# A change to a kernel

A Trainium2 kernel in Tile for eight cores. Each change is traced through the code before it is run; then its result is given, and at the end why.

## The inputs

From the reference program:

~~~python
D_MODEL = 2048
BATCH = 1
SEQ = 512
DEPTH = 1
ATTN_HEADS = 8
ATTN_QK_DIM = 64
ATTN_V_DIM = 2 * ATTN_QK_DIM
ATTN_QK_WIDTH = ATTN_HEADS * 2 * ATTN_QK_DIM
ATTN_WIDTH = ATTN_HEADS * ATTN_V_DIM
Q_BLOCK = 128
MLSTM_HEADS = 4
MLSTM_QK_DIM = 128
MLSTM_V_DIM = 256
MLSTM_QK_WIDTH = MLSTM_HEADS * MLSTM_QK_DIM
MLSTM_WIDTH = MLSTM_HEADS * MLSTM_V_DIM
CONV_WIDTH = 4
CHUNK = 64
N_MEM = 256
CROSS_HEADS = 4
CROSS_HEAD_DIM = 128
CROSS_WIDTH = CROSS_HEADS * CROSS_HEAD_DIM
D_FF = 4 * D_MODEL
EPS = 1e-6
IN_WIDTHS = (ATTN_QK_WIDTH, ATTN_QK_WIDTH, ATTN_WIDTH, 2 * MLSTM_QK_WIDTH, MLSTM_WIDTH, MLSTM_WIDTH, MLSTM_HEADS, MLSTM_HEADS, D_MODEL, D_MODEL)
IN_WIDTH = sum(IN_WIDTHS)
kernel_name = "hybrid_diffattn_mlstm_gated_block"
_drawn_inputs = setup_float32
def setup_float32(seed: int = 0) -> dict:
    key = jax.random.key(0)
    ks = iter(jax.random.split(key, 40))
    f32 = jnp.float32
    def normal(shape, scale):
        return jax.random.normal(next(ks), shape, f32) * scale
    def gain(shape):
        return 1.0 + normal(shape, 0.02)
    L = DEPTH
    return {
        "x": normal((BATCH, SEQ, D_MODEL), 1.0),
        "mem": normal((BATCH, N_MEM, D_MODEL), 1.0),
        "norm_mix": gain((L, D_MODEL)),
        "w_in": normal((L, D_MODEL, IN_WIDTH), D_MODEL ** -0.5),
        "b_igate": normal((L, MLSTM_HEADS), 0.1),
        "b_fgate": jnp.broadcast_to(jnp.linspace(3.0, 6.0, MLSTM_HEADS, dtype=f32), (L, MLSTM_HEADS)) + normal((L, MLSTM_HEADS), 0.1),
        "conv_w": normal((L, CONV_WIDTH, 2 * MLSTM_QK_WIDTH), CONV_WIDTH ** -0.5),
        "conv_b": normal((L, 2 * MLSTM_QK_WIDTH), 0.02),
        "lam_q1": normal((L, ATTN_QK_DIM), 0.1),
        "lam_k1": normal((L, ATTN_QK_DIM), 0.1),
        "lam_q2": normal((L, ATTN_QK_DIM), 0.1),
        "lam_k2": normal((L, ATTN_QK_DIM), 0.1),
        "attn_norm": gain((L, ATTN_V_DIM)),
        "mlstm_norm": gain((L, MLSTM_WIDTH)),
        "w_attn_br": normal((L, ATTN_WIDTH, D_MODEL), ATTN_WIDTH ** -0.5),
        "w_mlstm_br": normal((L, MLSTM_WIDTH, D_MODEL), MLSTM_WIDTH ** -0.5),
        "w_out": normal((L, D_MODEL, D_MODEL), D_MODEL ** -0.5),
        "norm_cross": gain((L, D_MODEL)),
        "norm_mem": gain((L, D_MODEL)),
        "w_cq": normal((L, D_MODEL, CROSS_WIDTH), D_MODEL ** -0.5),
        "w_ckv": normal((L, D_MODEL, 2 * CROSS_WIDTH), D_MODEL ** -0.5),
        "w_co": normal((L, CROSS_WIDTH, D_MODEL), CROSS_WIDTH ** -0.5),
        "norm_mlp": gain((L, D_MODEL)),
        "w_up": normal((L, D_MODEL, D_FF), D_MODEL ** -0.5),
        "w_down": normal((L, D_FF, D_MODEL), D_FF ** -0.5),
        "norm_final": gain((D_MODEL,)),
    }
def setup_float32(seed=0):
    import zlib
    import numpy as np
    out = dict(_drawn_inputs(seed))
    spreads = {}
    factors = {'norm_mix': 3.127,
     'b_igate': 64.0,
     'conv_b': 8.0,
     'lam_k1': 8.0,
     'lam_q2': 8.0,
     'attn_norm': 7.312,
     'mlstm_norm': 8.0,
     'norm_cross': 8.0,
     'norm_mem': 8.0,
     'norm_mlp': 9.848,
     'norm_final': 7.45}
    for name, (base, spread) in spreads.items():
        noise = np.random.default_rng([zlib.crc32(name.encode()), seed]).standard_normal(out[name].shape)
        drawn = base * np.exp(spread * noise) if base else spread * noise
        out[name] = __import__('jax').numpy.asarray(drawn.astype(out[name].dtype))
    for name, factor in factors.items():
        out[name] = (out[name] * factor).astype(out[name].dtype)
    return out
def setup_inputs():
    return {k: jnp.asarray(v).astype(jnp.bfloat16) for k, v in setup_float32(0).items()}
~~~

## The kernel

This version passes the check below. Parts that the changes do not touch are left out, as marked.

~~~python
from contextlib import ExitStack, contextmanager
import numpy as np
import concourse.bass as bass
import concourse.tile as tile
from concourse import mybir
F = mybir.ActivationFunctionType
A = mybir.AluOpType
AX = mybir.AxisListType
BF = mybir.dt.bfloat16
FH = mybir.dt.float16
F32 = mybir.dt.float32
D, S, NK = 2048, 512, 16
# ... lines 13 to 47 left out
def kernel(tc, ins, outs):
    nc = tc.nc
    V, T, SC, P, SY = nc.vector, nc.tensor, nc.scalar, nc.gpsimd, nc.sync
    out = outs[0]
    nbt, mmt = _tables()
    nb_d = nc.inline_tensor(nbt, name="negbias_tab")
    mm_d = nc.inline_tensor(mmt, name="mmask_tab")
# ... lines 55 to 86 stand in the diff
            if not hit:
                break
            o = max(q[1] for q in hit)
        o = (o + 31) // 32 * 32
        placed.append((o, o + b, t0, t1))
        OFF[nm] = (o, b)
    PLAN_END = max(q[1] for q in placed)
    with ExitStack() as es:
        tpid = T.partition_id()
        cst = es.enter_context(tc.sbuf_pool(name="cst", bufs=1))
        big = es.enter_context(tc.sbuf_pool(name="big", bufs=1))
        pp = es.enter_context(tc.psum_pool(name="pp", bufs=1))
        PB = {"acc": 2, "sp": 2, "ml": 2, "wt": 1, "po": 1}
        cnt = {}
        def pt_(tag, shape=(128, 512), dt=F32):
            return pp.tile(list(shape), dt, name=tag, tag=tag, bufs=PB[tag])
        def acc(shape=(128, 512), dt=F32):
            return pt_("acc", shape, dt)
        def ct(shape, dt=F32, name="c"):
            return cst.tile(list(shape), dt, name=name)
        def sb(name, shape, dt, slot=None):
            return big.tile(list(shape), dt, name=name, offset=OFF[slot or name][0])
# ... lines 109 to 112 left out
        def fs():
            return rot("fs", 4, [128, 520], F32)
        def ld(t, src):
            return SY.dma_start(out=t, in_=src)
# ... lines 117 to 119 left out
        def ldk(t, src, n):
            st = t.shape[1] // n
            for q in range(n):
                ld(t[:, q * st:(q + 1) * st, :], src[:, q * st:(q + 1) * st, :])
        xr = sb("xr", [128, 4, D], BF)
# ... lines 125 to 128 left out
        SC.dma_start(out=xr[:, :, 0:512], in_=xv[:, :, 0:512])
        for i, nm in enumerate(("norm_mix", "norm_mem")):
            ld(g4[16 * i:16 * i + 16, :], ins[nm][0].rearrange("(k p) -> k p", p=128))
        SC.dma_start(out=xr[:, :, 512:1024], in_=xv[:, :, 512:1024])
        ld(xr[:, :, 1024:1536], xv[:, :, 1024:1536])
        SC.dma_start(out=xr[:, :, 1536:2048], in_=xv[:, :, 1536:2048])
        wmqk = sb("wmqk", [128, NK, 128], BF)
        wv1 = sb("wv1", [128, NK, 136], BF)
        waq = sb("waq", [128, NK, 128], BF)
        wak = sb("wak", [128, NK, 128], BF)
        wv2 = sb("wv2", [128, NK, 256], BF)
        negb = sb("negb", [128, 512], F32)
# ... lines 141 to 143 left out
        lamv = sb("lamv", [128, 4, 64], BF)
        mmask = sb("mmask", [128, 128], F32)
# ... lines 146 to 172 left out
        wga = sb("wga", [128, NK, 256], BF)
        ldk(wga, wslice(O_GA, 256), 8)
        wgm = sb("wgm", [128, NK, 256], BF)
        ldk(wgm, wslice(O_GM, 256), 8)
        xo = sb("xo", [128, 4, 256], BF)
        ld(xo[:], ins["x"][0, :, bass.ds(pid * 256, 256)].rearrange("(t p) f -> p t f", p=128))
        mbuf = sb("memb", [128, 4, D], BF)
# ... lines 180 to 184 left out
        wckv = sb("wckv", [128, NK, 128], BF)
        ldk(wckv, ins["w_ckv"][0].rearrange("(k p) n -> p k n", p=128), 4)
        wab = sb("wab", [128, 8, 256], BF)
        ldk(wab, ins["w_attn_br"][0].rearrange("(k p) n -> p k n", p=128), 2)
        wmb = sb("wmb", [128, 8, 256], BF)
        ldk(wmb, ins["w_mlstm_br"][0].rearrange("(k p) n -> p k n", p=128), 2)
        wout = sb("wout", [128, NK, 256], BF)
        ldk(wout, ins["w_out"][0].rearrange("(k p) n -> p k n", p=128), 8)
        wcq = sb("wcq", [128, 2, 512], BF)
# ... lines 194 to 202 left out
        onesf = sb("onesf", [128, 128], F32)
        V.memset(onesf[:], 1.0)
        mhalf = ct([128, 8], F32, "mhalf")
# ... lines 206 to 227 left out
        xT = sb("xT", [128, NK, 512], FH)
# ... lines 229 to 231 left out
        SC.activation(out=warm[:], in_=mhalf[:, 0:1], func=F.Copy)
        def squares(q):
            for t in range(4):
                src = xr[:, t, q * 512:(q + 1) * 512]
# ... lines 236 to 263 left out
        Rx = sb("Rx", [128, 512], F32)
# ... lines 265 to 271 left out
        tri = sb("tri", [128, 128], F32)
        lt = sb("lt", [128, 2, 64], F32)
# ... lines 274 to 281 left out
        class Plan:
# ... lines 283 to 285 left out
            def add(self, prio, gen, ready=0.0):
                t = {"g": gen, "r": ready, "p": prio, "q": None}
                self._next(t)
                self.th.append(t)
# ... lines 290 to 293 left out
            def sig(self, key, delay=0.0):
                self.ev[key] = self.end + self.lag + delay
            def rel(self, tag):
                self.slots[tag].append(self.end + self.lag)
            def run_until(self, keys):
                while not keys or not all(k in self.ev for k in keys):
                    for t in self.th:
                        while t["q"] is not None and t["q"][0] == "W" and t["q"][1] in self.ev:
                            t["r"] = max(t["r"], self.ev[t["q"][1]])
                            self._next(t)
                    self.th = [t for t in self.th if t["q"] is not None]
                    c = []
                    for n, t in enumerate(self.th):
                        kind, what = t["q"][:2]
                        if kind == "E":
                            c.append((max(t["r"], self.free[what]), 1, t["p"], n, t))
                        elif kind == "A" and self.slots[what]:
                            c.append((max(t["r"], min(self.slots[what])), 0, t["p"], n, t))
                    if not c:
                        assert not keys and not self.th, (keys, [(t["p"], t["q"]) for t in self.th])
                        break
                    s0, kind, _, _, t0 = min(c)
                    if kind == 0:
                        tag = t0["q"][1]
                        self.slots[tag].remove(min(self.slots[tag]))
                        t0["r"] = s0
                        self._next(t0)
                        continue
                    e = t0["q"][1]
# ... lines 323 to 335 stand in the diff
        def W(key):
            return ("W", key)
        def Q(tag):
            return ("A", tag)
        def PE(c):
            return ("E", "PE", c)
        def mm(n, cnt=1):
            return PE(cnt * max(0.03, n * 0.000513))
        def DV(n, k=0.00104):
            return ("E", "DVE", 0.07 + n * k)
# ... lines 346 to 353 stand in the diff
        @contextmanager
        def exchange(dests):
            with tc.collective(replica_groups=G8, shared_outs=[d[:] for d in dests], sems=len(dests)) as cc:
                for d, s in zip(dests, cc.sems):
                    sem_of[id(d)] = s
                def send(dst, src, pat=AG, kind="repeat"):
                    sm = sem_of[id(dst)]
                    inc = cc.remote_dma_broadcast_einops(dst[:], src, remote_sem=sm, **{kind: pat})
                    cc.wait_inc(sm, inc, acquire=[dst[:]])
                yield send
        def gemm_g(ps, wt, c0, n0=0, n=512):
            for k0 in range(0, NK, 4):
                yield mm(n, 4)
                for k in range(k0, k0 + 4):
                    T.matmul(ps[:], lhsT=wt[:, k, c0:c0 + 128], rhs=xT[:, k, n0:n0 + n], start=(k == 0), stop=(k == NK - 1))
        def gemm_t(ps, wt, t, n):
            for k0 in range(0, NK, 4):
                yield mm(n, 4)
                for k in range(k0, k0 + 4):
                    T.matmul(ps[:], lhsT=xT[:, k, t * 128:(t + 1) * 128], rhs=wt[:, k, :], start=(k == 0), stop=(k == NK - 1))
        def bcast_g(cols, n, pb):
            yield PE(0.27 * n)
            for t in range(n):
                T.matmul(pb[:, t * 128:(t + 1) * 128], lhsT=cols[:, t:t + 1].to_broadcast([128, 128]), rhs=identf[:], start=True, stop=True)
        qkA = sb("qkA", [128, 8, 512], FH)
        attA = sb("attA", [128, 8, 512], FH)
        hmA = sb("hmA", [128, 8, 512], FH)
        ssA = ct([128, 8, 4], F32, "ssA")
        vm1 = sb("vm1", [128, 4, 129], FH)
        gz = ct([128, 4, 8], F32, "gz")
        va = sb("va", [128, 4, 128], FH)
        tho = sb("tho", [128, 4, 128], FH)
        qT = sb("qT", [128, 512], FH)
        kT = sb("kT", [128, 512], FH)
        Mx = sb("Mx", [128, 512], F32)
        acol = ct([128, 4], F32, "acol")
        Em = ct([128, 4], F32, "Em")
        hf = sb("hf", [128, 4, 128], FH)
        attf = sb("attf", [128, 512], F32)
        sqa = sb("sqa", [128, 512], BF)
        xoT = ct([128, 2, 512], BF, "xoT")
        tgs, yA, s1A, cqA, coA, x2A = {}, {}, {}, {}, {}, {}
# ... lines 396 to 436 left out
        def conv_g():
            yield Q("acc")
            ps = acc()
            yield W("x")
            yield from gemm_g(ps, wmqk, 0)
            sig("mqk_gemm")
            yield W("Rx")
# ... lines 444 to 447 left out
            V.tensor_mul(u[:, 3:515], ps[:], Rx[:])
            rel("acc")
            yield Q("ml")
            pcv = pt_("ml")
            yield mm(512, 4)
            for j in range(4):
                T.matmul(pcv[:], lhsT=cds[j][:], rhs=u[:, j:j + 512], start=(j == 0), stop=(j == 3))
            th = fs()[:].bitcast(FH)[:, 0:512]
            yield AC(512)
            SC.activation(out=th, in_=pcv[:], func=F.Tanh, scale=0.5, bias=hcb[:])
            yield DV(128)
            V.tensor_scalar_add(out=th, in0=th, scalar1=1.0)
            mqk = sb("mqk", [128, 512], FH)
            yield DV(570)
            V.scalar_tensor_tensor(out=mqk[:], in0=pcv[:], scalar=cols[:, 0:1], in1=th, op0=A.add, op1=A.mult)
# ... lines 463 to 469 stand in the diff
            for t in range(4):
                yield Q("sp")
                pv = pt_("sp", (128, 136))
                yield from gemm_t(pv, wv1, t, 136)
                S_.fork(0.5, v1e_g(t, pv))
            for t in range(4):
# ... lines 476 to 481 left out
            yield AC(1900)
            SC.activation(out=la[:], in_=gif[:, 1, :], func=F.Abs)
            SC.activation(out=la[:], in_=la[:], func=F.Exp, scale=-1.0)
            SC.activation(out=la[:], in_=la[:], func=F.Ln, bias=1.0)
# ... lines 486 to 490 left out
            V.tensor_tensor_scan(out=lx[:, 1:4], data0=onesf[:, 0:3], data1=lf[:, 0:3], initial=0.0, op0=A.mult, op1=A.add)
# ... lines 492 to 533 left out
        def mE_g():
            yield W("Mx")
            for t in range(4):
# ... lines 537 to 541 left out
                ee = rot("ee", 4, [128, 512], F32)
# ... lines 543 to 549 left out
        def mlstm_g():
            yield W("qk")
            pts = []
            for t in range(4):
# ... lines 554 to 561 left out
                pt = rot("pt", 4, [128, 512], FH)
# ... lines 563 to 565 left out
                pts.append(pt)
            yield W("vm1")
            yield W("Em")
            yield Q("ml")
            yield Q("ml")
            pn = [pt_("ml", (128, 2, 129)) for _ in range(2)]
            yield mm(129, 10)
            for jt in range(4):
                for t in range(jt + 1):
                    T.matmul(pn[jt // 2][:, jt % 2, :], lhsT=pts[t][:, (jt - t) * 128:(jt - t + 1) * 128], rhs=vm1[:, t, :], start=(t == 0), stop=(t == jt))
            rden = ct([128, 4], F32, "rden")
            yield AC(60)
            for h in range(2):
                SC.activation(out=rden[:, 2 * h:2 * h + 2].unsqueeze(2), in_=pn[h][:, :, 128:129], func=F.Abs)
            yield DV(190)
            V.tensor_max(rden[:], rden[:], Em[:])
            V.reciprocal(rden[:], rden[:])
            ssm = ct([128, 4], F32, "ssm")
            yield AC(1400)
            for jt in range(4):
                jm = rot("jm", 2, [128, 128], F32)
# ... lines 587 to 593 stand in the diff
            rel("ml")
            rel("ml")
            sig("hf")
        def hm_g():
            yield W("hf")
            for t in range(4):
                yield W(f"tho{t}")
            hg = sb("hg", [128, 4, 128], FH)
            yield DV(512)
            V.scalar_tensor_tensor(out=hg[:], in0=tho[:], scalar=1.0, in1=hf[:], op0=A.add, op1=A.mult)
            yield W("ss")
            ssp = ct([128, 4], F32, "ssp")
            yield DV(20)
            V.tensor_reduce(out=ssp[:], in_=ssA[:, bass.ds((vpid // 2) * 2, 2), :].rearrange("p a b -> p b a"), axis=AX.X, op=A.add)
            rm = yield from rsq_g(ssp[:], 4, 1.0 / 256, "rm")
            yield Q("ml")
            tp = pt_("ml", (128, 512), FH)
            for jt in range(4):
                yield DV(30)
                V.tensor_scalar_mul(out=hg[:, jt, :], in0=hg[:, jt, :], scalar1=rm[:, jt:jt + 1])
            yield mm(128, 4)
            for jt in range(4):
                T.transpose(tp[:, 128 * jt:128 * jt + 128], hg[:, jt, :], identh[:])
            hmT = sb("hmT", [128, 512], FH)
            yield DV(330)
            V.tensor_scalar_mul(out=hmT[:], in0=tp[:], scalar1=gml[:])
# ... lines 620 to 626 stand in the diff
                yield W(f"a{key}go")
                yield Q("acc")
                ps = acc()
                yield from gemm_g(ps, wt, 0)
                S_.fork(0.5, aqke_g(ps, key))
        def aqke_g(ps, key):
            yield W("Rx")
            yield DV(512)
            if key == "q":
                V.scalar_tensor_tensor(out=qT[:], in0=ps[:], scalar=-0.125, in1=Rx[:], op0=A.mult, op1=A.mult)
            else:
                V.tensor_mul(kT[:], ps[:], Rx[:])
            rel("acc")
            sig(key)
        def v2_g():
            yield W("v2go")
            for t in range(4):
                tag = ("acc", "po")[t % 2]
                yield Q(tag)
                pv = pt_(tag, (128, 256))
                yield from gemm_t(pv, wv2, t, 256)
# ... lines 648 to 659 left out
        def attS_g(i, m):
# ... lines 661 to 665 left out
                sp = pt_("sp")
# ... lines 667 to 678 left out
                dd = rot("dd", 4, [128, 128], FH)
# ... lines 680 to 689 left out
        def attW_g():
# ... lines 691 to 710 left out
            po = pt_("po")
            yield mm(128, 10)
            for i in range(4):
                for b in range(i + 1):
                    T.matmul(po[:, 128 * i:128 * i + 128], lhsT=va[:, b, :], rhs=wTs[i][:, b * 128:(b + 1) * 128], start=(b == 0), stop=(b == i))
            yield AC(512)
            SC.activation(out=sqa[:], in_=po[:], func=F.Square)
            S_.fork(1, attf_g(po))
            yield Q("sp")
            pss = pt_("sp", (128, 4))
            yield PE(0.1)
            for t in range(4):
                T.matmul(pss[:, t:t + 1], lhsT=sqa[:, 128 * t:128 * t + 128], rhs=onesb[:, 0:1], start=True, stop=True)
            ra = yield from rsq_g(pss[:], 4, 1.0 / 128, "ra")
            rel("sp")
            yield Q("sp")
            pb = pt_("sp")
            yield from bcast_g(ra, 4, pb)
            attT = sb("attT", [128, 512], FH)
            yield W("attf")
            yield DV(560)
            V.scalar_tensor_tensor(out=attT[:], in0=pb[:], scalar=gat[:], in1=attf[:], op0=A.mult, op1=A.mult)
# ... lines 733 to 739 stand in the diff
            rel("po")
            sig("attf")
        mss = ct([128, 2, 2], F32, "mss")
        def memsq_g():
            yield W("memgo")
            for t in range(2):
                for q in range(2):
                    jmm = sb("jmm", [128, 1024], BF)
                    yield AC(1000)
                    SC.activation(out=jmm[:], in_=memr[:, t, 1024 * q:1024 * q + 1024], func=F.Square, accum_out=mss[:, t, q:q + 1])
            ms2 = ct([128, 2], F32, "ms2")
            yield DV(10)
            V.tensor_reduce(out=ms2[:], in_=mss[:], axis=AX.X, op=A.add)
            rmem = yield from rsq_g(ms2[:], 2, 1.0 / D, "rmem")
            yield Q("wt")
            pbm = pt_("wt", (128, 256))
            yield from bcast_g(rmem, 2, pbm)
            Rm = sb("Rm", [128, 256], F32)
            yield DV(256)
            V.tensor_copy(Rm[:], pbm[:])
            rel("wt")
            for k in range(NK):
                yield W(f"mt{k}")
            yield W("ckvgo")
            yield Q("po")
            pc = pt_("po", (128, 256))
            for k0 in range(0, NK, 4):
                yield mm(256, 4)
                for k in range(k0, k0 + 4):
                    T.matmul(pc[:], lhsT=wckv[:, k, :], rhs=memT[:, k, :], start=(k == 0), stop=(k == NK - 1))
            ck = sb("ck", [128, 256], FH)
            yield DV(256)
            V.tensor_mul(ck[:], pc[:], Rm[:])
            rel("po")
# ... lines 774 to 780 stand in the diff
                yield Q("ml")
                tp = pt_("ml", (128, 256), BF)
                yield mm(128, 2)
                for t in range(2):
                    T.transpose(tp[:, t * 128:(t + 1) * 128], memr[:, t, k * 128:(k + 1) * 128], identb[:])
                if par:
                    yield DV(190)
                    V.tensor_scalar_mul(out=memT[:, k, :], in0=tp[:], scalar1=gT[:, 16 + k:17 + k])
                else:
                    yield AC(280)
                    SC.activation(out=memT[:, k, :], in_=tp[:], func=F.Copy, scale=gT[:, 16 + k:17 + k])
                rel("ml")
                sig(f"mt{k}")
        wcqh = wcq[:].bitcast(FH)
        def xo_g():
            yield W("xogo")
            for j in range(2):
                yield Q("ml")
                tp = pt_("ml", (128, 512), BF)
                yield mm(128, 4)
                for t in range(4):
                    T.transpose(tp[:, t * 128:(t + 1) * 128], xo[:, t, j * 128:(j + 1) * 128], identb[:])
# ... lines 803 to 811 left out
        cv = [None]
        def cv_g():
            yield W("ck")
            cv[0] = sb("cv", [128, 2, 4, 128], FH)
# ... lines 816 to 825 left out
        def gates_g(h):
            yield W(f"g{h}go")
            for gi, wt in enumerate((wga, wgm)):
                for j in range(2):
                    yield Q("acc")
                    ps = acc((128, 256))
# ... lines 832 to 836 left out
        def gatee_g(ps, h, gi, j):
            zg = rot("zg", 2, [128, 256], F32)
# ... lines 839 to 841 left out
            tg = sb(f"tg{4 * h + 2 * gi + j}", [128, 256], FH)
# ... lines 843 to 846 left out
        def y_g(h):
# ... lines 848 to 853 left out
            ya = sb(f"ya{h}", [128, 2, 256], F32)
            for j in range(2):
                yield Q("acc")
                ps = acc((128, 256))
                for k0 in (0, 4):
                    yield mm(256, 4)
                    for k in range(k0, k0 + 4):
                        T.matmul(ps[:], lhsT=wab[:, k, 128 * j:128 * j + 128], rhs=attA[:, k, hs], start=(k == 0), stop=(k == 7))
                yield DV(256)
                V.scalar_tensor_tensor(out=ya[:, j, :], in0=tgs[h, 0, j][:], scalar=1.0, in1=ps[:], op0=A.add, op1=A.mult)
                rel("acc")
            yield W("hm")
            for j in range(2):
                yield Q("acc")
                ps = acc((128, 256))
                for k0 in (0, 4):
                    yield mm(256, 4)
                    for k in range(k0, k0 + 4):
                        T.matmul(ps[:], lhsT=wmb[:, k, 128 * j:128 * j + 128], rhs=hmA[:, k, hs], start=(k == 0), stop=(k == 7))
                ym = sb(f"ym{h}{j}", [128, 256], F32)
                yield DV(256)
                V.scalar_tensor_tensor(out=ym[:], in0=tgs[h, 1, j][:], scalar=1.0, in1=ps[:], op0=A.add, op1=A.mult)
                rel("acc")
                yb = sb(f"yb{h}{j}", [128, 256], FH)
                yield DV(256)
# ... lines 879 to 885 stand in the diff
            yield W("xo")
            yield Q("acc")
            yield Q("acc")
            po = [acc((128, 256)), acc((128, 256))]
            for jj in range(2):
                yield W(f"y{h}{jj}")
                for j in range(2):
                    for k0 in (0, 4):
                        yield mm(256, 4)
                        for k in range(k0, k0 + 4):
                            T.matmul(po[j][:], lhsT=wout[:, 2 * k + jj, 128 * j:128 * j + 128], rhs=yA[h, jj][:, k, :], start=(jj == 0 and k == 0), stop=(jj == 1 and k == 7))
            x1b = sb(f"x1b{h}", [128, 2, 256], FH)
            sq1 = sb(f"sq1{h}", [128, 2, 256], BF)
            for j in range(2):
                yield DV(256)
                V.scalar_tensor_tensor(out=x1b[:, j, :], in0=po[j][:], scalar=0.5, in1=xoT[:, j, hs], op0=A.mult, op1=A.add)
            sig(f"x1b{h}")
            aw[h, "x1b"] = x1b
            for j in range(2):
                yield AC(256)
                SC.activation(out=sq1[:, j, :], in_=x1b[:, j, :], func=F.Square)
            yield Q("ml")
            pss = pt_("ml", (128, 256))
            yield mm(256, 2)
            for j in range(2):
                T.matmul(pss[:], lhsT=onesb[:], rhs=sq1[:, j, :], start=(j == 0), stop=(j == 1))
            s1s = sb(f"s1s{h}", [128, 8, 32], F32)
            yield AC(256)
            SC.activation(out=s1s[:].rearrange("p a b -> p (a b)"), in_=pss[:], func=F.Copy)
# ... lines 915 to 921 stand in the diff
            rel("acc")
            rel("acc")
            sig(f"x1{h}")
        def cq_g(h):
            yield W(f"x1b{h}")
            x1b = aw[h, "x1b"]
            cqS = sb(f"cqS{h}", [128, 8, 4, 32], FH)
            for g in range(2):
                yield Q("sp")
                pqs = pt_("sp", (128, 2, 256))
                yield mm(256, 4)
                for a in range(2):
                    for j in range(2):
                        T.matmul(pqs[:, a, :], lhsT=wcqh[:, j, 128 * (2 * g + a):128 * (2 * g + a) + 128], rhs=x1b[:, j, :], start=(j == 0), stop=(j == 1))
                yield AC(256)
                SC.activation(out=cqS[:, :, 2 * g, :], in_=pqs[:, 0, :].rearrange("p (s t) -> p s t", s=8), func=F.Copy)
                yield DV(256)
                V.tensor_copy(cqS[:, :, 2 * g + 1, :], pqs[:, 1, :].rearrange("p (s t) -> p s t", s=8))
# ... lines 940 to 946 stand in the diff
            yield DV(256)
            V.tensor_reduce(out=s1t[:], in_=s1A[h][:].rearrange("p r t -> p t r"), axis=AX.X, op=A.add)
            yield Q("sp")
            psr = pt_("sp", (128, 1))
            yield PE(0.1)
            for d in range(4):
                T.matmul(psr[32 * d:32 * d + 32, :], lhsT=s1t[0:1, :], rhs=identf[0:1, 0:1], start=True, stop=True, skip_group_check=True, tile_position=(0, 32 * d))
            rc = yield from rsq_g(psr[:], 1, 1.0 / D, f"rc{h}")
            rel("sp")
# ... lines 956 to 960 left out
        def cross_g(h):
            yield W(f"cq{h}")
            yield Q("ml")
            pq = pt_("ml", (128, 128))
            yield mm(128, 8)
            for r in range(8):
                T.matmul(pq[:], lhsT=identh[:], rhs=cqA[h][:, r, :], start=(r == 0), stop=(r == 7))
            cqT = sb(f"cqT{h}", [128, 128], FH)
# ... lines 969 to 985 left out
            cp = sb(f"cp{h}", [128, 256], FH)
# ... lines 987 to 991 left out
            cd = sb(f"cd{h}", [128, 128], FH)
            yield DV(200)
            V.reciprocal(cr[:], cl[:])
            V.tensor_scalar_mul(out=cd[:], in0=identh[:], scalar1=cr[:])
            yield Q("po")
            tp = pt_("po", (128, 2, 128))
            yield mm(128, 2)
            for mt in range(2):
                T.matmul(tp[:, mt, :], lhsT=cp[:, mt * 128:(mt + 1) * 128], rhs=cd[:], start=True, stop=True)
            cpT = sb(f"cpT{h}", [128, 2, 128], FH)
            yield DV(256)
            V.tensor_copy(cpT[:], tp[:])
            rel("po")
            yield W("cv")
            yield Q("ml")
            pco = pt_("ml", (128, 4, 32))
            yield PE(0.24)
            for g in range(4):
                for mt in range(2):
                    T.matmul(pco[:, g, :], lhsT=cv[0][:, mt, g, :], rhs=cpT[:, mt, 32 * g:32 * g + 32], start=(mt == 0), stop=(mt == 1), skip_group_check=True)
            co = sb(f"co{h}", [128, 128], FH)
            yield DV(128)
            V.tensor_copy(co[:], pco[:].rearrange("p a b -> p (a b)"))
# ... lines 1015 to 1021 stand in the diff
            yield W(f"x1{h}")
# ... lines 1023 to 1043 stand in the diff
        ubs = {}
        def up_g(h):
# ... lines 1046 to 1052 stand in the diff
                    yield W(f"x2{h}{jj}")
                    for k0 in (0, 4):
                        yield mm(256, 4)
                        for k in range(k0, k0 + 4):
                            T.matmul(ps[:], lhsT=wup[j // 4][:, 2 * k + jj, 128 * (j % 4):128 * (j % 4) + 128], rhs=x2A[h, jj][:, k, :], start=(jj == 0 and k == 0), stop=(jj == 1 and k == 7))
                if j == 7:
                    sig(f"up{h}")
                if j % 2 == 0:
                    ub = rot("ub", 4, [128, 2, 256], BF)
                S_.fork(0.5, upe_g(ps, ub, h, j))
        def upe_g(ps, ub, h, j):
            rl_ = rot("rl", 2, [128, 256], F32)
            yield DV(256)
            V.tensor_relu(rl_[:], ps[:])
            rel("acc")
            yield AC(256)
            SC.activation(out=ub[:, j % 2, :], in_=rl_[:], func=F.Square)
            if j % 2:
                ubs[h, j // 2] = ub
                sig(f"u{h}{j // 2}")
        def usend_g():
            yield W("Cc")
            for h in range(2):
                for q in range(4):
# ... lines 1077 to 1083 stand in the diff
            yield W("sq20")
            yield W("sq21")
            yield Q("ml")
            pss = pt_("ml", (128, 4))
            yield PE(0.2)
            for t in range(4):
                for j in range(2):
                    T.matmul(pss[:, t:t + 1], lhsT=sq2[:, j, 128 * t:128 * t + 128], rhs=onesb[:, 0:1], start=(j == 0), stop=(j == 1), skip_group_check=True)
            s2 = ct([128, 4], F32, "s2")
            yield DV(4)
            V.tensor_copy(s2[:], pss[:])
# ... lines 1095 to 1101 stand in the diff
                tp = pt_("ml", (128, 256))
                yield PE(0.5)
                for j in range(2):
                    T.transpose(tp[:, j * 128:(j + 1) * 128], x1[:, j, t * 128:(t + 1) * 128], identf[:])
                yield DV(256)
                V.tensor_copy(x2t[:, t, :], tp[:])
# ... lines 1108 to 1110 left out
            V.tensor_reduce(out=s2t[:], in_=s2A[:].rearrange("p a b -> p b a"), axis=AX.X, op=A.add)
            V.tensor_scalar(out=r2[:], in0=s2t[:], scalar1=1.0 / D, scalar2=EPS, op0=A.mult, op1=A.add)
            V.reciprocal(r2[:], r2[:])
        for key, at in (("par1", 20.0), ("par2", 26.0), ("par3", 36.0), ("v1go", 25.5), ("aqgo", 29.0), ("akgo", 32.0), ("v2go", 38.0), ("g1go", 45.5), ("xogo", 56.0), ("memgo", 56.0),
                        ("ckvgo", 52.5), ("wcqgo", 62.5), ("wabgo", 54.0), ("wmbgo", 55.6), ("woutgo", 61.6), ("y1go", 0.0)):
            S_.ev[key] = at
        with exchange([qkA, ssA, attA, hmA]) as send:
# ... lines 1118 to 1128 left out
            S_.add(4, aqk_g())
            S_.add(5, v2_g())
            S_.add(11.5, xo_g())
            S_.add(11, memT_g(0))
            S_.add(11, memT_g(1))
            S_.add(10, memsq_g())
            S_.add(12, gates_g(0))
# ... lines 1136 to 1144 stand in the diff
            for j in range(2):
                yA[h, j] = sb(f"yA{h}{j}", [128, 8, 256], FH)
            s1A[h] = sb(f"s1A{h}", [128, 8, 32], F32)
            cqA[h] = sb(f"cqA{h}", [128, 8, 128], FH)
            coA[h] = sb(f"coA{h}", [128, 8, 128], FH)
            x2A[0, h] = sb(f"x2A0{h}", [128, 8, 256], BF)
            dests += [yA[h, 0], yA[h, 1], s1A[h], cqA[h], coA[h], x2A[0, h]]
        x1 = sb("x1", [128, 2, 512], F32)
        sq2 = sb("sq2", [128, 2, 512], BF)
        with exchange(dests) as send:
            snd[1] = send
            sig("Cb")
            for h in range(2):
                S_.add(3 + h, y_g(h))
                S_.add(2 + 2 * h, wout_g(h))
                S_.add(2 + 2 * h, cq_g(h))
                S_.add(1 + 2 * h, rc_g(h))
                S_.add(1 + 2 * h, cross_g(h))
# ... lines 1163 to 1171 stand in the diff
            x2A[1, j] = sb(f"x2A1{j}", [128, 8, 256], BF)
        s2A = ct([128, 8, 4], F32, "s2A")
        uA = {(h, q): sb(f"uA{h}{q}", [128, 8, 512], BF) for h in range(2) for q in range(4)}
# ... lines 1175 to 1188 stand in the diff
            for t in range(4):
                ps = pt_("wt" if t % 2 else "po", (128, 256))
# ... lines 1191 to 1197 stand in the diff
                j3 = rot("j3", 2, [128, 256], F32)
                SC.activation(out=j3[:], in_=x3[:], func=F.Square, accum_out=pk[:, 128:129])
                V.tensor_mul(pk[:, 0:128].bitcast(BF), x3[:], gfin[:])
                send(fA[t], pk[:])
                sf = ct([128, 1], F32, f"sf{t}")
                V.tensor_reduce(out=sf[:], in_=fA[t][:, :, 128:129].rearrange("p a b -> p b a"), axis=AX.X, op=A.add)
                rf = rsq(sf[:], 1, 1.0 / D, f"rf{t}")
                ob = rot("ob", 2, [128, 8, 256], BF)
                ov = out[0, t * 128:(t + 1) * 128, :].rearrange("p (r f) -> p r f", r=8)
                for q in range(2):
                    V.tensor_scalar_mul(out=ob[:, 4 * q:4 * q + 4, :], in0=fA[t][:, 4 * q:4 * q + 4, 0:128].bitcast(BF), scalar1=rf[:])
                    SY.dma_start(out=ov[:, 4 * q:4 * q + 4, :], in_=ob[:, 4 * q:4 * q + 4, :])
~~~

## The check

Each version is built for the chip and then run in the instruction-level simulator with its race detector on. The run must end, and the outputs must be finite and agree with the reference within bounds. A version can fail by a data race, a semaphore race, a deadlock, NaN or inf, wrong values, a read of memory that it has not written, or a refusal by the build. The simulator fills memory that was never written with NaN and refuses most reads of bytes that still belong to an earlier tile. Tile gives a tile its slot at its first write; tiles of one tag take their slots in the order in which the code first writes them, while other ready work may be reordered; a deadlock over slots is found when the kernel is built.

## Change 1, to the kernel above

~~~diff
--- before.py
+++ after.py
@@ -55,32 +55,32 @@
     id_d = nc.inline_tensor(np.eye(128, dtype=np.float32), name="ident_tab")
     pid = SY.partition_id()
     vpid = V.partition_id()
-    TB = [("xr", 16384, 0, 27), ("wmqk", 4096, 0, 27), ("wv1", 4352, 0, 33), ("waq", 4096, 0, 37), ("wak", 4096, 0, 42), ("wv2", 8192, 0, 51),
-          *[(f"fs{i}", 2080, 0, 66) for i in range(4)], ("xT", 16384, 0, 75), ("Rx", 2048, 0, 75), ("negb", 2048, 0, 62),
-          ("mmask", 512, 0, 62), ("onesf", 512, 0, 62), ("tri", 512, 0, 62), ("lamv", 512, 0, 40), ("lt", 512, 0, 40), *[(f"cd4{i}", 256, 0, 40) for i in range(4)],
-          ("u", 1056, 0, 40), ("mqk", 1024, 0, 45), ("qkA", 8192, 0, 54), ("va", 1024, 0, 62), ("vm1", 1056, 0, 62), ("tho", 1024, 0, 62),
-          ("Mx", 2048, 30, 54), *[(f"Md{i}", 512, 30, 54) for i in range(2)], *[(f"pt{i}", 1024, 30, 54) for i in range(4)],
-          *[(f"ee{i}", 2048, 30, 54) for i in range(4)], *[(f"pe{i}", 1024, 30, 62) for i in range(4)],
-          *[(f"wT{i}", 1024, 30, 62) for i in range(4)], *[(f"dd{i}", 256, 30, 62) for i in range(4)], *[(f"jm{i}", 512, 30, 62) for i in range(2)],
-          *[(n, 1024, 30, 62) for n in ("hg", "hf", "hmT", "sqa", "attT")], ("attf", 2048, 30, 62),
-          ("qT", 1024, 0, 62), ("kT", 1024, 0, 62), ("attA", 8192, 0, 84), ("hmA", 8192, 0, 84),
-          ("wga", 8192, 0, 75), ("wgm", 8192, 0, 75), *[(f"tg{i}", 512, 47, 86) for i in range(8)], *[(f"zg{i}", 1024, 47, 75) for i in range(2)],
-          ("wab", 4096, 28, 86), ("wmb", 4096, 28, 86), ("wout", 8192, 28, 97), ("wcq", 2048, 28, 97), ("xo", 2048, 28, 60),
-          ("memb", 16384, 28, 66), ("wckv", 4096, 28, 66), ("jmm", 2048, 28, 66), ("Rm", 1024, 28, 66), ("ck", 512, 28, 70),
-          ("ckA", 4096, 55, 106), ("cv", 2048, 60, 106), ("yA00", 4096, 55, 82), ("yA01", 4096, 55, 82), ("yA10", 4096, 55, 96), ("yA11", 4096, 55, 96),
-          *[(f"{n}{h}", b, 55, 110) for n, b in (("s1A", 1024), ("cqA", 2048), ("coA", 2048)) for h in range(2)],
-          *[(f"ya{h}", 2048, 58, 90) for h in range(2)], *[(f"ym{h}{j}", 1024, 58, 90) for h in range(2) for j in range(2)],
-          *[(f"yb{h}{j}", 512, 58, 95) for h in range(2) for j in range(2)], ("x1", 4096, 67, 130),
-          *[(f"{n}{h}", b, 67, 106) for n, b in (("x1b", 1024), ("sq1", 1024), ("cqS", 2048), ("s1s", 1024), ("s1t", 128), ("cqT", 256), ("cp", 512), ("cpT", 512), ("co", 256), ("cd", 256)) for h in range(2)],
-          ("sq2", 2048, 85, 140), *[(f"x2b{h}{j}", 512, 85, 116) for h in range(2) for j in range(2)],
-          *[(f"x2A0{j}", 4096, 55, 175) for j in range(2)], *[(f"x2A1{j}", 4096, 96, 175) for j in range(2)],
-          ("wup0", 16384, 67, 175), ("wup1", 16384, 76, 175), ("wdn", 32768, 107, 300),
-          *[(f"uA{h}{q}", 8192, 96, 300) for h in range(2) for q in range(4)], *[(f"fA{t}", 4128, 176, 300) for t in range(4)],
-          *[(f"rl{i}", 1024, 96, 300) for i in range(2)], *[(f"ub{i}", 1024, 96, 300) for i in range(4)], ("x2t", 4096, 140, 300),
-          *[(f"x3{i}", 1024, 140, 300) for i in range(2)], *[(f"pk{i}", 544, 140, 300) for i in range(2)], *[(f"j3{i}", 1024, 140, 300) for i in range(2)],
-          *[(f"ob{i}", 4096, 180, 300) for i in range(2)]]
+    TB = [("xr", 16384, 0, 26), ("wmqk", 4096, 0, 26), ("wv1", 4352, 0, 35), ("waq", 4096, 0, 37), ("wak", 4096, 0, 43), ("wv2", 8192, 0, 58),
+          *[(f"fs{i}", 2080, 0, 57) for i in range(4)], ("xT", 16384, 0, 95), ("Rx", 2048, 0, 96), ("negb", 2048, 0, 55),
+          ("mmask", 512, 0, 49), ("onesf", 512, 0, 45), ("tri", 512, 0, 40), ("lamv", 512, 0, 40), ("lt", 512, 0, 40), *[(f"cd4{i}", 256, 0, 33) for i in range(4)],
+          ("u", 1056, 0, 33), ("mqk", 1024, 0, 39), ("qkA", 8192, 0, 51), ("va", 1024, 0, 62), ("vm1", 1056, 0, 53), ("tho", 1024, 0, 60),
+          ("Mx", 2048, 30, 50), *[(f"Md{i}", 512, 30, 50) for i in range(2)], *[(f"pt{i}", 1024, 30, 53) for i in range(4)],
+          *[(f"ee{i}", 2048, 30, 52) for i in range(4)], *[(f"pe{i}", 1024, 30, 59) for i in range(4)],
+          *[(f"wT{i}", 1024, 30, 62) for i in range(4)], *[(f"dd{i}", 256, 30, 59) for i in range(4)], *[(f"jm{i}", 512, 30, 55) for i in range(2)],
+          ("hg", 1024, 40, 65), ("hf", 1024, 40, 61), ("hmT", 1024, 40, 69), ("sqa", 1024, 40, 64), ("attT", 1024, 40, 72), ("attf", 2048, 40, 68),
+          ("qT", 1024, 0, 54), ("kT", 1024, 0, 54), ("attA", 8192, 0, 98), ("hmA", 8192, 0, 102),
+          ("wga", 8192, 0, 84), ("wgm", 8192, 0, 95), *[(f"tg{i}", 512, 58, 102) for i in range(8)], *[(f"zg{i}", 1024, 58, 96) for i in range(2)],
+          ("wab", 4096, 28, 98), ("wmb", 4096, 28, 102), ("wout", 8192, 28, 109), ("wcq", 2048, 28, 111), ("xo", 2048, 28, 80),
+          ("memb", 16384, 28, 78), ("wckv", 4096, 28, 78), ("jmm", 2048, 50, 65), ("Rm", 1024, 60, 79), ("ck", 512, 70, 82),
+          ("ckA", 4096, 68, 115), ("cv", 2048, 78, 118), ("yA00", 4096, 68, 88), ("yA01", 4096, 68, 91), ("yA10", 4096, 68, 107), ("yA11", 4096, 68, 110),
+          ("s1A0", 1024, 68, 95), ("s1A1", 1024, 68, 114), ("cqA0", 2048, 68, 98), ("cqA1", 2048, 68, 116), ("coA0", 2048, 68, 114), ("coA1", 2048, 68, 128),
+          *[(f"ya{h}", 2048, 70, 103) for h in range(2)], *[(f"ym{h}{j}", 1024, 70, 103) for h in range(2) for j in range(2)],
+          *[(f"yb{h}{j}", 512, 70, 106) for h in range(2) for j in range(2)], ("x1", 4096, 85, 160),
+          *[(f"{n}{h}", b, 85, 120) for n, b in (("x1b", 1024), ("sq1", 1024), ("cqS", 2048), ("s1s", 1024), ("s1t", 128), ("cqT", 256), ("cp", 512), ("cpT", 512), ("co", 256), ("cd", 256)) for h in range(2)],
+          ("sq2", 2048, 95, 130), *[(f"x2b{h}{j}", 512, 95, 140) for h in range(2) for j in range(2)],
+          *[(f"x2A0{j}", 4096, 68, 135) for j in range(2)], *[(f"x2A1{j}", 4096, 110, 160) for j in range(2)],
+          ("wup0", 16384, 62, 150), ("wup1", 16384, 66, 160), ("wdn0", 8192, 82, 300), ("wdn1", 8192, 90, 300), ("wdn2", 8192, 100, 300), ("wdn3", 8192, 105, 300),
+          *[(f"uA{h}{q}", 8192, 112, 300) for h in range(2) for q in range(4)], *[(f"fA{t}", 4128, 161, 300) for t in range(4)],
+          *[(f"rl{i}", 1024, 100, 160) for i in range(2)], *[(f"ub{i}", 1024, 100, 163) for i in range(4)], ("x2t", 4096, 161, 300),
+          *[(f"x3{i}", 1024, 161, 300) for i in range(2)], *[(f"pk{i}", 544, 161, 300) for i in range(2)], *[(f"j3{i}", 1024, 161, 300) for i in range(2)],
+          *[(f"ob{i}", 4096, 165, 300) for i in range(2)]]
     OFF, placed = {}, []
-    for nm, b, t0, t1 in sorted(TB, key=lambda e: (e[1] < 500, -e[3], -e[1])):
+    for nm, b, t0, t1 in sorted(TB, key=lambda e: (e[1] < 2000, -e[3], -e[1])):
         o = 0
         while True:
             hit = [q for q in placed if q[2] < t1 and t0 < q[3] and q[0] < o + b and o < q[1]]
@@ -323,13 +323,13 @@
                     s0, _, _, _, t0 = min((x for x in c if x[1] and x[4]["q"][1] == e and x[0] <= s0 + 0.2), key=lambda x: (x[2], x[0], x[3]))
                     self.end = s0 + t0["q"][2]
                     self.free[e] = self.end
-                    lag = {"PE": 0.25, "DVE": 0.13, "ACT": 0.2, "POOL": 0.15}[e]
+                    lag = {"PE": 0.25, "DVE": 0.13, "ACT": 0.2, "POOL": 0.15, "DMA": 0.0}[e]
                     t0["r"] = self.end
                     self.lag = lag
                     self._next(t0)
                     if t0["q"] is not None and (t0["q"][0] != "E" or t0["q"][1] != e or e != "PE"):
                         t0["r"] += lag
-        S_ = Plan({"PE": 22.0, "DVE": 27.0, "ACT": 25.0, "POOL": 22.0})
+        S_ = Plan({"PE": 22.0, "DVE": 27.0, "ACT": 25.0, "POOL": 22.0, "DMA": 0.0})
         S_.slots = {"acc": [0.0] * 2, "sp": [0.0] * 2, "ml": [0.0] * 2, "wt": [0.0], "po": [0.0], "pd": [0.0] * 4, "ya": [0.0]}
         S_.ev = {"rx": 27.0, "Rx": 29.0, "x": 22.0}
         sig, rel = S_.sig, S_.rel
@@ -346,8 +346,10 @@
         def AC(n):
             return ("E", "ACT", 0.1 + n * 0.0009)
         PO, PW = ("E", "POOL", 0.1), ("E", "POOL", 1.0)
-        def X(mb, q=1.5):
-            return 0.9 + mb * 2.9 + q
+        def xsig(key, mb, q=1.6):
+            at = max(S_.free["DMA"], S_.end + 0.9)
+            S_.free["DMA"] = at + 2.91 * mb
+            S_.ev[key] = at + 2.91 * mb + q
         AG = "R p f -> S p R f"
         A2A = "R p S f -> S p R f"
         sem_of = {}
@@ -463,7 +465,7 @@
             rel("ml")
             yield PO
             snd[0](qkA, mqk[:])
-            sig("qk", X(1, 5))
+            xsig("qk", 1, 3)
         def v1_g():
             yield W("mqk_gemm")
             yield W("v1go")
@@ -587,7 +589,7 @@
                 SC.activation(out=jm[:], in_=pn[jt // 2][:, jt % 2, 0:128], func=F.Square, scale=rden[:, jt:jt + 1], accum_out=ssm[:, jt:jt + 1])
             yield PO
             snd[0](ssA, ssm[:])
-            sig("ss", X(0.02, 4))
+            xsig("ss", 0.02, 3.5)
             yield DV(800)
             for jt in range(4):
                 V.tensor_scalar_mul(out=hf[:, jt, :], in0=pn[jt // 2][:, jt % 2, 0:128], scalar1=rden[:, jt:jt + 1])
@@ -620,7 +622,7 @@
             rel("ml")
             yield PO
             snd[0](hmA, hmT[:])
-            sig("hm", X(1, 2))
+            xsig("hm", 1)
         def aqk_g():
             yield W("mqk_gemm")
             for wt, dst, key in ((waq, qT, "q"), (wak, kT, "k")):
@@ -733,7 +735,7 @@
             rel("sp")
             yield PO
             snd[0](attA, attT[:])
-            sig("att", X(1, 2))
+            xsig("att", 1)
         def attf_g(po):
             yield DV(512)
             V.tensor_copy(attf[:], po[:])
@@ -774,7 +776,7 @@
             yield W("Cb")
             yield PO
             snd[1](ckA, ck[:])
-            sig("ck", X(0.5, 2))
+            xsig("ck", 0.5)
         def memT_g(par):
             yield W("memgo")
             for k in range(par, NK, 2):
@@ -879,7 +881,7 @@
                 V.tensor_add(yb[:], ym[:], ya[:, j, :])
                 yield PO
                 snd[1](yA[h, j], yb[:])
-                sig(f"y{h}{j}", X(0.5))
+                xsig(f"y{h}{j}", 0.5)
         def wout_g(h):
             hs = slice(256 * h, 256 * h + 256)
             yield W(f"y{h}0")
@@ -915,7 +917,7 @@
             rel("ml")
             yield PO
             snd[1](s1A[h], s1s[:], A2A, "rearrange")
-            sig(f"s1{h}", X(0.1))
+            xsig(f"s1{h}", 0.13)
             for j in range(2):
                 yield DV(256)
                 V.scalar_tensor_tensor(out=x1[:, j, hs], in0=po[j][:], scalar=0.5, in1=xoT[:, j, hs], op0=A.mult, op1=A.add)
@@ -940,7 +942,7 @@
                 rel("sp")
             yield PO
             snd[1](cqA[h], cqS[:].rearrange("p s h t -> p s (h t)"), A2A, "rearrange")
-            sig(f"cq{h}", X(0.25))
+            xsig(f"cq{h}", 0.25)
         def rc_g(h):
             yield W(f"s1{h}")
             s1t = sb(f"s1t{h}", [128, 32], F32)
@@ -1015,7 +1017,7 @@
             rel("ml")
             yield PO
             snd[1](coA[h], co[:])
-            sig(f"co{h}", X(0.25))
+            xsig(f"co{h}", 0.25)
         def wco_g(h):
             hs = slice(256 * h, 256 * h + 256)
             yield W(f"co{h}")
@@ -1023,21 +1025,21 @@
             if h:
                 yield W("Cc")
             for j in range(2):
-                yield Q("acc")
-                ps = acc((128, 256))
+                yield Q("sp")
+                ps = pt_("sp", (128, 256))
                 yield mm(256, 4)
                 for g in range(4):
                     T.matmul(ps[:].rearrange("p (r t) -> p r t", r=8), lhsT=wco[:, g, 128 * j:128 * j + 128],
                              rhs=coA[h][:].rearrange("p r (h t) -> p r h t", h=4)[:, :, g, :], start=(g == 0), stop=(g == 3))
                 yield DV(256)
                 V.tensor_add(x1[:, j, hs], ps[:], x1[:, j, hs])
-                rel("acc")
+                rel("sp")
                 x2b = sb(f"x2b{h}{j}", [128, 256], BF)
                 yield AC(300)
                 SC.activation(out=x2b[:], in_=x1[:, j, hs], func=F.Copy, scale=gmlp[:, j:j + 1])
                 yield PO
                 snd[1 + h](x2A[h, j], x2b[:])
-                sig(f"x2{h}{j}", X(0.5))
+                xsig(f"x2{h}{j}", 0.5)
                 yield AC(256)
                 SC.activation(out=sq2[:, j, hs], in_=x1[:, j, hs], func=F.Square)
             sig(f"sq2{h}")
@@ -1046,7 +1048,10 @@
             yield W(f"x2{h}0")
             if h:
                 yield W("up0")
+            yield W("wup0")
             for j in range(8):
+                if j == 4:
+                    yield W("wup1")
                 yield Q("acc")
                 ps = acc((128, 256))
                 for jj in range(2):
@@ -1077,7 +1082,7 @@
                     yield W(f"u{h}{q}")
                     yield PO
                     snd[2](uA[h, q], ubs[h, q][:].rearrange("p a b -> p (a b)"))
-                    sig(f"uA{h}{q}", X(1))
+                    xsig(f"uA{h}{q}", 1)
         r2 = ct([128, 4], F32, "r2")
         x2t = sb("x2t", [128, 4, 256], F32)
         def s2_g():
@@ -1095,7 +1100,7 @@
             rel("ml")
             yield PO
             snd[2](s2A, s2[:])
-            sig("s2", X(0.02, 5))
+            xsig("s2", 0.02)
             yield W("up1")
             for t in range(4):
                 yield Q("ml")
@@ -1136,9 +1141,30 @@
             S_.run_until(("att", "hm"))
         wup = [None, None]
         wuv = ins["w_up"][0].rearrange("(k p) n -> p k n", p=128)
-        def ld_wup(q):
-            wup[q] = sb(f"wup{q}", [128, NK, 512], BF)
-            ldk(wup[q], wuv[:, :, 512 * q:512 * q + 512], 16)
+        wdv = ins["w_down"][0].rearrange("(k p) n -> p k n", p=128)
+        wdn = [None] * 4
+        gate = ct([128, 1], F32, "gate")
+        dep = mybir.DependencyInfo(mybir.DependencyClass.Sync, mybir.DependencyReason.DATA)
+        def wl_g(mk, st, src, n, c):
+            t = mk()
+            for q in range(n):
+                yield ("E", "DMA", c)
+                yield AC(1)
+                at = SC.activation(out=gate[:], in_=mhalf[:, 0:1], func=F.Copy)
+                d = ld(t[:, q * st:(q + 1) * st, :], src[:, q * st:(q + 1) * st, :])
+                tc.add_manual_dep(d.ins, at.ins.name, dep, reason="paced load")
+        def mk_w(lst, i, name, k, n):
+            def mk():
+                lst[i] = sb(name, [128, k, n], BF)
+                return lst[i]
+            return mk
+        def wls_g():
+            for q in range(2):
+                yield from wl_g(mk_w(wup, q, f"wup{q}", NK, 512), 1, wuv[:, :, 512 * q:512 * q + 512], NK, 0.37)
+                sig(f"wup{q}", 2.0)
+            for q in range(4):
+                yield W(("y10", "y11", "co0", "x200")[q])
+                yield from wl_g(mk_w(wdn, q, f"wdn{q}", 16, 256), 4, wdv[:, 16 * q:16 * q + 16, :], 4, 0.78)
         ckA = sb("ckA", [128, 8, 256], FH)
         dests = [ckA]
         for h in range(2):
@@ -1163,9 +1189,8 @@
             S_.add(1, wco_g(0))
             S_.add(11, cv_g())
             S_.add(12, gates_g(1))
+            S_.add(20, wls_g())
             S_.run_until(("g1", "y00"))
-            ld_wup(0)
-            ld_wup(1)
             S_.add(14, up_g(0))
             S_.run_until(("x201", "co1"))
         for j in range(2):
@@ -1175,14 +1200,10 @@
         with exchange([x2A[1, 0], x2A[1, 1], s2A, *uA.values()]) as send:
             snd[2] = send
             sig("Cc", 1.0)
-            wdn = sb("wdn", [128, 64, 256], BF)
-            wdv = ins["w_down"][0].rearrange("(k p) n -> p k n", p=128)
             S_.add(2, wco_g(1))
             S_.add(3, usend_g())
             S_.add(5, s2_g())
             S_.add(15, up_g(1))
-            S_.run_until(("x210", "x211"))
-            ldk(wdn, wdv, 16)
             S_.run_until(())
         fA = [sb(f"fA{t}", [128, 8, 129], F32) for t in range(4)]
         with exchange(fA) as send:
@@ -1191,7 +1212,7 @@
                 o = 128 * (t % 2)
                 for j in range(8):
                     for r in range(8):
-                        T.matmul(ps[:], lhsT=uA[t // 2, j // 2][:, r, 256 * (j % 2) + o:256 * (j % 2) + o + 128], rhs=wdn[:, 8 * r + j, :], start=(j == 0 and r == 0), stop=(j == 7 and r == 7))
+                        T.matmul(ps[:], lhsT=uA[t // 2, j // 2][:, r, 256 * (j % 2) + o:256 * (j % 2) + o + 128], rhs=wdn[r // 2][:, 8 * (r % 2) + j, :], start=(j == 0 and r == 0), stop=(j == 7 and r == 7))
                 x3 = rot("x3", 2, [128, 256], F32)
                 V.scalar_tensor_tensor(out=x3[:], in0=ps[:], scalar=r2[:, t:t + 1], in1=x2t[:, t, :], op0=A.mult, op1=A.add)
                 pk = rot("pk", 2, [128, 129], F32)
~~~

### Trace

1. The hunks in order.
 - `TB` gets new lifetimes, `wdn` becomes `wdn0..3`, and the sort threshold goes from 500 to 2000 bytes; all offsets in pool `big` move.
 - The lag table and `Plan` get a "DMA" resource.
 - `X` becomes `xsig`, and each send's event moves to it.
 - `wco_g` takes PSUM tag `sp` instead of `acc`.
 - `up_g` waits on `wup0`, and on `wup1` at j == 4.
 - `ld_wup` and the `wdn` load go; `wl_g`, `mk_w`, `wls_g` and the tile `gate` come, with a manual dependency per load.
 - The last matmul reads `wdn[r // 2][:, 8 * (r % 2) + j, :]`.

2. Plan keys. Does "DMA" work as an engine? `("E", "DMA", c)` finds `self.free["DMA"]` = 0.0 and lag 0.0. `xsig` raises `S_.free["DMA"]` and writes `S_.ev[key]`. The keys awaited in `wls_g`, `("y10", "y11", "co0", "x200")`, are all written by `xsig(f"y{h}{j}")`, `xsig(f"co{h}")` and `xsig(f"x2{h}{j}")`. `wup0` and `wup1` come from `sig(f"wup{q}", 2.0)`. Every key has a writer, so this closes.

3. Weight indices. `wdn[q]` is filled from `wdv[:, 16 * q:16 * q + 16, :]` in 4 pieces of 4. The old index 8r + j splits as 16(r // 2) + 8(r % 2) + j: r=0, j=0 gives tile 0 row 0; r=3, j=5 gives tile 1 row 13, old row 29; r=7, j=7 gives tile 3 row 15, old row 63. `wup` is loaded in 16 pieces of one k. `S_.run_until(())` ends only with no thread left, so all four `wdn` are loaded before the last exchange. Closed.

4. The added activation reads `mhalf[:, 0:1]` and writes `gate`, both SBUF tiles, legal for ScalarE. The manual dependency names the load and the activation that precedes it. The printed lines give no reverse dependency, so no cycle appears here. How the builder treats `DependencyClass.Sync` is not visible.

5. PSUM. `wco_g` takes one `sp` tile per j and does `rel("sp")` after the add. `up_g(0)` may hold an `acc` while it waits for `x201`; `wco_g(0)` no longer needs `acc`, so nothing circular arises. The tag keeps two banks. Closed.

6. Placement. Tiles of 2000 bytes or more come first, by falling end time, then falling size. The end-300 group:
 - `wdn0..3`: 0 to 32768.
 - `uA`, 8 × 8192: 32768 to 98304.
 - `fA0..3`, 4128 each, from 161: 98304 to 114816.
 - `x2t`, 4096, from 161: 114816 to 118912.
 - `ob`, two of 4096: 118912 to 127104.

 The end-160 group follows: `wup1` (66 to 160), then `x1` (85 to 160), then `x2A10` and `x2A11`. `wup1` collides in time with `wdn` and `uA` but not with `fA`, since `q[2] < t1` is 161 < 160. It goes to 98304 to 114688. `x1` meets `wdn`, `uA` and `wup1`, and goes to 114688 to 118784.

7. Space. Continuing: `x2A1` ends at 126976, `wup0` at 143360, `x2A0` at 151552, `sq2` 153600, `coA1` 155648, `cqS` 159744, `cv` 161792, `cqA1` 163840, `ckA` 167936, `coA0` 169984, `memb` 186368. The small tiles add roughly 9 KiB, to about 195000 bytes. The Trainium skill's SBUF page gives about 208 KiB usable (212992). The `cst` pool is partly left out, so the total cannot be formed, but no overflow shows.

8. Loads against old tenants. `wdn2` (16384 to 24576) lies over `attA` by the same rule, ending 98 against 100. `wls_g` reaches it after `y10`, `y11` and `co0`, and `y11` is sent after the last `attA` read in `y_g(1)`. `wdn3` lies over `ya` and `wmb`, whose last reads also precede `y11`. Closed.

9. Does any pair in step 6 overlap in bytes while the code still needs the older tile? `x1` is 114688 to 118784 and `x2t` is 114816 to 118912: they share 114816 to 118784, 3968 bytes of each partition. The plan allows it because 160 < 161. Only the table's times separate them.

10. The code that uses both is one loop of `s2_g`, t = 0..3: `tp = pt_("ml", (128, 256))`, then `T.transpose(tp[...], x1[:, j, t * 128:(t + 1) * 128], identf[:])`, then `V.tensor_copy(x2t[:, t, :], tp[:])`. At t=0 the copy is the first write of `x2t`, so the tile needs its bytes there. At t=1, 2 and 3 the transposes still read `x1`. The lifetimes interleave, so no time separates them.

11. Trip by trip, with `ml` at two slots.
 - t=0: the transposes fill the first `ml` tile. The copy into `x2t` needs `x1` released, which needs all its readers done, up to the transposes of t=3.
 - t=1: the transposes fill the second `ml` tile. Its copy also belongs to `x2t` and follows on VectorE.
 - t=2: a third `ml` tile needs the first released, hence the t=0 copy done.
 - The t=0 copy waits for the transposes of t=2 and t=3; those wait for the t=0 copy.

 This is a cycle. Could reordering break it? Other ready work may move, but tiles of one tag are first written in code order and only two `ml` slots exist.

12. Was this already so before? The old `x2t` was also at 114816, from 140, and the old `x1` was 67 to 130. There `wup0` took 98304 to 114688, `sq2` 114688 to 116736, and `x2A00` (55 to 175) 118912 to 123008. The gap 116736 to 118912 was too short for 4096 bytes, so `x1` went further up. The old plan allowed the overlap in time too but did not realise it; the new ends and sizes do.

13. Remaining spots. `x1` also lies over `wga` (114688 to 122880, ends 84). `wga` is read in `gates_g`, and the first write of `x1` in `wout_g(0)` follows `y00` and `y01`; that order rests on the plan's times and looks adequate. `fA` lies over `wup1`, but opens after `S_.run_until(())`. `uA` lies over `xT`, `wout` and `hmA`, and its exchange opens after `run_until(("x201", "co1"))`.

14. Weighing. The index split, keys and loads hold. The `x1` and `x2t` overlap follows from the printed table and the loop alone, on every schedule, and ends in a wait cycle between a slot in `big` and the `ml` slots, which should be met when the kernel is built. A second possibility is that the overwrite is let through and seen as a read of another tile's bytes, but allocation at first write points to the cycle. The forecast is a deadlock.

Verdict before the run: it deadlocks (chance of passing: 6 in 100).

### Result

The version deadlocked.

~~~text
concourse.bass_interp.DeadlockException: Deadlock detected!
Tile ml_2127 (needed by I-2128, InstMatmult from kernel.py::1110) is waiting for a slot of tag 'ml' (without tag= or offset=, a tile's tag is its name) of pool 'pp' (bufs=2); all of that tag's slots are held by ml_2115, ml_2123.
Tile x2t_414 (needed by I-2120, InstTensorCopy from kernel.py::1112) is waiting for a slot of tag 'offset=114816 bytes=4096 bufs=1 align_bytes=32' of pool 'big' (bufs=1); live tiles on the bytes of that tag's free slots: x1_1052.
Tile fA3_2142 (needed by I-2143, InstRemoteDMABroadcastHostgenTriggerAnt from kernel.py::358) is waiting for a slot of tag 'offset=110688 bytes=4128 bufs=1 align_bytes=32' of pool 'big' (bufs=1); live tiles on the bytes of that tag's free slots: x1_1052.
If the tiles on a line above must be live at the same time, raise bufs= for their tag or give some of them another tag.
If tiles on the same bytes must be live at the same time, give one of them other bytes, for example with offset= or a larger ring window.
Core 0, ins I-2126, InstTensorCopy from kernel.py::1112 deadlocked waiting for instruction I-2120, InstTensorCopy from kernel.py::1112 to start in instruction I-2126
Core 0, ins I-2129, InstMatmult from kernel.py::1110 deadlocked waiting for instruction I-2128, InstMatmult from kernel.py::1110 to start in instruction I-2129
Core 0, ins I-2130, InstTensorCopy from kernel.py::1112 deadlocked waiting for instruction I-2128, InstMatmult from kernel.py::1110 to complete in instruction I-2130
Core 0, ins I-2130, InstTensorCopy from kernel.py::1112 deadlocked waiting for instruction I-2129, InstMatmult from kernel.py::1110 to complete in instruction I-2130
Core 0, ins I-2130, InstTensorCopy from kernel.py::1112 deadlocked waiting for instruction I-2126, InstTensorCopy from kernel.py::1112 to start in instruction I-2130
[cut]
~~~

## Trying a fix

Steps 9 to 11 found this fault. x2t_414 waits for offset=114816 under live x1_1052, and ml_2115 and ml_2123 hold both ml slots, so ml_2127 waits too. fA3_2142's line is the same x1 still live. The repair must make the lifetimes of x1 and x2t meet in the table.

~~~diff
--- before.py
+++ after.py
@@ -77,5 +77,5 @@
           ("wup0", 16384, 62, 150), ("wup1", 16384, 66, 160), ("wdn0", 8192, 82, 300), ("wdn1", 8192, 90, 300), ("wdn2", 8192, 100, 300), ("wdn3", 8192, 105, 300),
           *[(f"uA{h}{q}", 8192, 112, 300) for h in range(2) for q in range(4)], *[(f"fA{t}", 4128, 161, 300) for t in range(4)],
-          *[(f"rl{i}", 1024, 100, 160) for i in range(2)], *[(f"ub{i}", 1024, 100, 163) for i in range(4)], ("x2t", 4096, 161, 300),
+          *[(f"rl{i}", 1024, 100, 160) for i in range(2)], *[(f"ub{i}", 1024, 100, 163) for i in range(4)], ("x2t", 4096, 159, 300),
           *[(f"x3{i}", 1024, 161, 300) for i in range(2)], *[(f"pk{i}", 544, 161, 300) for i in range(2)], *[(f"j3{i}", 1024, 161, 300) for i in range(2)],
           *[(f"ob{i}", 4096, 165, 300) for i in range(2)]]
~~~

x2t stays at 114816. With 159 < 160, x1 goes to 118912 and x2A10, x2A11 to 123008 and 127104. x2A00 fits at 114688, so the large late tiles end only 128 bytes higher, and space should suffice. wga likely moves to 118784, still under x1, whose first write had completed its wait before. The wait cycle is gone. The risk is a race or a value fault that the build's deadlock hid. Chance of passing: 73 in 100.

The patched version passed the check.

The run confirms that the wait cycle is gone and that the table's new layout fits and passes; the patched version was not run on a chip. The patch cures the fault by giving up the byte sharing of `x1` and `x2t`. By the table `x1` no longer meets `fA3` either, and now lies on the bytes of the first `ob` tile, which is first written only in the last exchange. "The repair must make the lifetimes of x1 and x2t meet in the table" is too narrow: a separate offset outside the table's planning would also part them.

## Why change 1 failed

The rule is that a tile's first write waits for the live tiles on its bytes, and a wait for something later in the same loop can end only if the loop can reach it first. The message states the first half. Two `ml` slots cannot carry four trips while the first copy into `x2t`, which would free the first slot, waits for the reads of `x1` in the last trips. Before the change, the first-fit search kept the pair apart by the size of a gap, although the listed times let them share.

On a chip. The build stops while the instructions are being ordered, so no program exists and nothing reaches a chip.

The trace in hindsight. Steps 9 to 11 decided it. One clause is false: step 1 says that all offsets in `big` move, but `uA`, `fA`, `x2t` and `ob` keep theirs, as step 12 itself says of `x2t`. Step 12's old gap is 2176 bytes, too small for 4096. Step 13 placed `fA` over `wup1` but left out that `fA3`, 110688 to 114816, also meets `x1`. The result settles step 14's doubt: a wait cycle came, with no overwrite let through. Step 4's manual dependency rested on unseen builder behaviour, step 7's total and step 13's `wga` order partly on left-out lines or plan times; the patched version passed with the dependency and its own layout, so none of these stood in the way there.

To carry over. When a hand-written lifetime table sets offsets, compute the new offsets and check each overlapping pair against the code: if a loop first writes one tile while later trips still read the other, that write waits for those reads. It is a deadlock when the reads in turn need something that only that write frees, as when a PSUM tag has fewer slots than the loop has trips. Letting the two intervals overlap in the table keeps such a pair on separate bytes.
